# A change to a kernel

A Trainium2 kernel in raw Bass. Each change is traced through the code before it is run; then its result is given, and at the end why.

## The inputs

From the reference program:

~~~python
D_MODEL = 1024
BATCH = 1
SEQ = 256
DEPTH = 2
HEAD_DIM = 64
POOL_WIDTH = D_MODEL // 4
POOL_WINDOWS = (2, 4, 8, 16)
N_POOL_GROUPS = len(POOL_WINDOWS)
POOL_GROUP_DIM = POOL_WIDTH // N_POOL_GROUPS
CONV_WIDTH = (3 * D_MODEL) // 8
CONV_KERNEL = 31
SGU_WIDTH = D_MODEL - POOL_WIDTH - CONV_WIDTH
SGU_HEADS = SGU_WIDTH // HEAD_DIM
CHUNK = 128
D_MIX = POOL_WIDTH + CONV_WIDTH + SGU_WIDTH
D_IN = POOL_WIDTH + 2 * CONV_WIDTH + 2 * SGU_WIDTH
D_FF = ((8 * D_MODEL // 3 + 127) // 128) * 128
N_EXPERTS = 8
TOP_K = 2
D_FF_EXPERT = 7 * D_MODEL // 2
N_MOD = 6
EPS = 1e-6
CTX_LEN = 256
GRID_W = 64
HG_WIDTH = D_MODEL // 2
HG_DIM = 128
HG_HEADS = HG_WIDTH // HG_DIM
CHUNK_2 = 64
DA_WIDTH = D_MODEL // 4
DA_HEADS = 4
DA_V = DA_WIDTH // DA_HEADS
DA_QK = DA_V // 2
DA_QK_WIDTH = DA_HEADS * 2 * DA_QK
Q_BLOCK = 128
ROPE_THETA = 10000.0
ROPE_AXIS_DIM = DA_QK // 2
FT_WIDTH = D_MODEL // 4
FT_GROUPS = 4
MIX_WIDTH = HG_WIDTH + DA_WIDTH + FT_WIDTH
def setup_inputs(seed=0):
    out = dict(first_inputs(seed))
    for name, value in second_inputs(seed + 1).items():
        if name != "x":
            out[name + "_2"] = value
    return out
def setup_inputs(seed=0):
    import zlib
    import numpy as np
    out = dict(_drawn_inputs(seed))
    spreads = {}
    factors = {'conv_b': 5.903,
     'conv_ln_b': 4.011,
     'router_b': 4.011,
     'norm_g_2': 3.037,
     'hg_lb_logits_2': 8.0,
     'hg_onorm_2': 8.0,
     'da_subln_2': 8.0}
    for name, (base, spread) in spreads.items():
        noise = np.random.default_rng([zlib.crc32(name.encode()), seed]).standard_normal(out[name].shape)
        drawn = base * np.exp(spread * noise) if base else spread * noise
        out[name] = __import__('jax').numpy.asarray(drawn.astype(out[name].dtype))
    for name, factor in factors.items():
        out[name] = (out[name] * factor).astype(out[name].dtype)
    return out
~~~

## The kernel

This version passes the check below. Parts that the changes do not touch are left out, as marked.

~~~python
import math
from contextlib import ExitStack
import numpy as np
import concourse.bass as bass
from concourse import mybir
ALU = mybir.AluOpType
ACT = mybir.ActivationFunctionType
F32 = mybir.dt.float32
U8 = mybir.dt.uint8
I32 = mybir.dt.int32
AX_X = mybir.AxisListType.X
P = 128
D = 1024
KC = D // P
SEQ = 256
# ... lines 16 to 18 left out
TAPS = 31
PAD = TAPS // 2
SGU_HEADS = 6
N_MOD = 6
MODC = N_MOD * KC
FF = 2816
FFC = FF // P
GU = 256
# ... lines 27 to 29 left out
SLOTS = 4
HG = 512
HEADS = 4
# ... lines 33 to 38 left out
class Count:
    def __init__(self):
        self.n, self.k, self.per, self.it = {}, {}, {}, None
    def up(self, sem, by=1):
        s = id(sem)
        if self.it is None:
            self.n[s] = self.n.get(s, 0) + by
            return self.n[s]
        assert s in self.per, sem
        self.k[s] = self.k.get(s, 0) + by
        return self.it * self.per[s] + (self.n.get(s, 0) + self.k[s])
    def at(self, sem):
        s = id(sem)
        now = self.n.get(s, 0) + self.k.get(s, 0)
        return now if self.it is None else self.it * self.per[s] + now
    def begin(self, it, *per):
        self.it, self.per, self.k = it, {id(s): n for s, n in per}, {}
    def end(self, passes, step=1):
        for s, n in self.per.items():
            assert self.k.get(s, 0) == n * step, (self.k.get(s, 0), n)
            self.n[s] = self.n.get(s, 0) + n * passes
        self.it, self.per, self.k = None, {}, {}
MOD_GROUPS = 3
# ... lines 62 to 69 stand in the diff
    return (0,) if M < 2 else (1, 2)
FIRST_TILES = {2: [(0, 2), (0, 3), (1, 2), (0, 0), (0, 1), (1, 3), (1, 0), (1, 1)],
               3: [(b, t) for b in range(2) for t in range(4)]}
TURNED_IN = {2: {2: 0, 3: 1}, 3: {0: 2, 1: 3}}
def first_cols(L, b, t):
    return slice(0, 512) if L == 2 or t < TX else slice(256, 512) if b == 0 else slice(0, 256)
def cover_tiles(T):
    return [(0, t) for t in range(4)] if T == 4 else [(b, t) for t in range(2) for b in range(2)]
def cover_turn(T):
    return 2 if T == 4 else 1
def cover_loads(T):
    return 1 if T == 4 else 2
# ... lines 82 to 93 left out
def shape_constants():
# ... lines 95 to 108 left out
    for g, w in enumerate(POOL_WINDOWS):
        for t in range(SEQ):
            lo, hi = max(t - w // 2, 0), min(t + w // 2, SEQ)
# ... lines 112 to 138 left out
def program(nc, a, out, stages):
    ctx = ExitStack()
    with ctx:
        def sb(name, shape, dt=F32):
            return ctx.enter_context(nc.sbuf_tensor("sb_" + name, shape, dt))
        def sem(name):
            return ctx.enter_context(nc.semaphore(name))
        ring = [sb(f"weights{j}", [P, KC, 512]) for j in range(SLOTS)]
        x = sb("x", [P, 4, D])
        hT = sb("hT", [P, KC, 512])
# ... lines 149 to 160 left out
        cond = sb("cond", [P, KC, 32])
# ... lines 162 to 171 left out
        arena = sb("arena", [P, 16384])
        def view(off, *shape):
            n = int(np.prod(shape))
            names = "abcd"[:len(shape)]
            v = arena[:, off:off + n]
            if len(shape) > 1:
                v = v.rearrange(f"p ({' '.join(names)}) -> p {' '.join(names)}",
                                **{c: s for c, s in zip(names[1:], shape[1:])})
            return v
# ... lines 181 to 199 left out
        def ff_space(T):
            n = FFC * T * P
            return view(0, FFC, T * P), view(n, 2, T * P)
# ... lines 203 to 209 stand in the diff
        diag_ffn = view(9216, 2, KC, P)
        diag_moe = view(15360, KC, P)
        moe_ring = ring + [view(4096 * j, KC, 512) for j in range(3)]
        hT_flat = hT[:, :, :].rearrange("p k t -> p (k t)")
        mix_flat = mixT[:, :, :].rearrange("p k t -> p (k t)")
        def part(flat, off, *shape):
            n = int(np.prod(shape))
            names = "abcd"[:len(shape)]
            v = flat[:, off:off + n]
            if len(shape) > 1:
                v = v.rearrange(f"p ({' '.join(names)}) -> p {' '.join(names)}",
                                **{c: s for c, s in zip(names[1:], shape[1:])})
            return v
# ... lines 223 to 245 left out
        xn_flat = xn[:, :, :].rearrange("p s n -> p (s n)")
        gate_flat = gate_bc[:, :, :].rearrange("p s n -> p (s n)")
        q_dec = view(12288, 2, 2, HG)
        state = part(mix_flat, 1024, 2, HEADS, P)
        dqk = part(mix_flat, 0, 4, 512)
        bounds = cols[:, 118:134].rearrange("p (d l h) -> p d l h", d=2, l=2)
        bound_cols = sb("bound_cols", [P, 3, 2, HEADS])
# ... lines 253 to 258 stand in the diff
        fu = part(gate_flat, 1280, 512)
        k_dec = part(gate_flat, 0, 2, 2, HG)
        probs = view(14336, 2, 512)
        weights = view(15360, 2, 512)
        wT = part(mix_flat, 0, 2, 4, P)
        od_tok = part(mix_flat, 1024, 4, 256)
        od_square = part(gate_flat, 1792, 256)
# ... lines 266 to 269 left out
        psum = ctx.enter_context(nc.psum_tensor("banks", [P, 8, 512], F32))
# ... lines 271 to 279 left out
        rows_ready = sem("rows_ready")
        rows_copied = sem("rows_copied")
        mods_turned = sem("mods_turned")
        sums_linked = sem("sums_linked")
# ... lines 284 to 286 left out
        gate_ready = sem("gate_ready")
# ... lines 288 to 291 left out
        hT_act = sem("hT_act")
        hT_dve = sem("hT_dve")
        proj = sem("proj_ready")
        dve_link = sem("dve_link")
# ... lines 296 to 315 left out
        gu_done = sem("gu_done")
        silu_done = sem("silu_done")
        hb_done = sem("hb_done")
        down_done = sem("down_done")
        y_gated = sem("y_gated")
        y_squared = sem("y_squared")
        cover_turned = sem("cover_turned")
        cover_copied = sem("cover_copied")
# ... lines 324 to 351 left out
        silu_done_e = sem("expert_silu_done")
        hb_done_e = sem("expert_hb_done")
# ... lines 354 to 359 stand in the diff
            return landed if L < 2 else landed2
        def freed_of(L):
            return freed if L < 2 else freed2
# ... lines 363 to 366 left out
        def mods_of_ffn(L):
            gu, down = GU_MODS.get(L, []), DOWN_MODS.get(L, [])
            return gu + [[]] * (11 - len(gu)), down + [[]] * (6 - len(down))
# ... lines 370 to 375 stand in the diff
            return MIXER_MODS.get(L, (None, ()))
        def turned_at(M, g):
            return (144 if M == 2 and g < 2 else 0) + 48 * g
        def ff_banks(u, T):
            if T == 4:
                return psum[:, 2 * (u % 2), :], psum[:, 2 * (u % 2) + 1, :]
            return psum[:, u % 2, 0:T * P], psum[:, u % 2, T * P:2 * T * P]
# ... lines 383 to 434 left out
        def down_bank(T, n, t):
            return ((4, 5, 0, 1), (2, 3, 4, 5))[n][t] if T == 4 else 2 + 2 * n + t
# ... lines 437 to 471 left out
        DOWN = [(n, kb) for n in range(2) for kb in range(3)]
# ... lines 473 to 476 left out
        slot_k2048 = [r[:, :, :].rearrange("p k n -> p (k n)").rearrange("p (k n) -> p k n", n=2048) for r in ring]
# ... lines 478 to 480 left out
        def _(sp):
# ... lines 482 to 488 left out
            def claim(j, it=0, step=0):
                frd = freed_of(L)[j]
                sp.wait_ge(frd, it + (c.at(frd) + step + 1))
            turn = [0, 0]
            uses = {}
# ... lines 494 to 499 left out
            def plain(src):
# ... lines 501 to 503 left out
                for lo, hi in ((0, h), (h, k)):
                    sp.dma_start(ring[j][:, lo:hi, 0:src.shape[2]], src[:, lo:hi, :]).then_inc(landed_of(L)[j], 16)
                c.up(freed_of(L)[j])
            def mods(loads):
                for M, n in loads:
# ... lines 509 to 511 left out
                    for kk in range(2):
                        sp.dma_start(slot_k2048[j][:, kk, :], ada[M][:, 2 * r + kk, g * 2048:(g + 1) * 2048])\
                            .then_inc(landed_of(L)[j], 16)
                    c.up(freed_of(L)[j])
            def ffn(gate, up, down):
# ... lines 517 to 522 stand in the diff
                    c.up(freed_of(L)[j])
                    mods(with_gu[b])
                for s, (n, kb) in enumerate(DOWN):
                    plain(down[:, kb * 8:min(kb * 8 + 8, FFC), n * 512:(n + 1) * 512])
                    mods(with_down[s])
            def moe(batch):
                def expert(e):
                    for s in range(21):
# ... lines 531 to 534 left out
                        if s < 12:
                            u, quarter = divmod(s, 4)
                            for h, w in enumerate((moe_gate, moe_up)):
                                sp.dma_start(slot_wide[j][:, :, h, :],
                                             w[bass.ds(e, 1), :, 2 * quarter:2 * quarter + 2, u * D:(u + 1) * D])\
                                    .then_inc(landed_of(L)[j], 16)
                        elif s < 14:
                            half = s - 12
                            for h, w in enumerate((moe_gate, moe_up)):
                                sp.dma_start(slot_gu[j][:, :, h, :],
                                             w[bass.ds(e, 1), :, 4 * half:4 * half + 4, 3 * D:FFE])\
                                    .then_inc(landed_of(L)[j], 16)
                        else:
                            lo = 4 * (s - 14)
                            for h in range(2):
                                sp.dma_start(slot_k1024[j][:, 2 * h:2 * h + 2, :],
                                             moe_down[bass.ds(e, 1), :, lo + 2 * h:lo + 2 * h + 2, :])\
                                    .then_inc(landed_of(L)[j], 16)
# ... lines 553 to 657 left out
        def banks(lo, n=1):
# ... lines 659 to 662 left out
        def _(pe):
            c = Count()
            owed = []
            def tag(ins):
                if owed:
                    ins.then_inc(owed.pop(0), 1)
                return ins
# ... lines 670 to 672 left out
            def transpose(dst, src, n=P):
                return pe.transpose(dst, src, ident[0:n, 0:n])
# ... lines 675 to 680 left out
            def take(L):
                j, at = reserve(L)
                pe.wait_ge(landed_of(L)[j], at)
# ... lines 684 to 686 left out
            def mods_sum(L, M, g, bank):
                j, use = mod_at[M, 4 * g + 3]
                pe.wait_ge(freed_of(L)[j], use + 1)
                conds = conds_of(M)
# ... lines 691 to 697 stand in the diff
                j = take(L)
                for kk in range(2):
                    for q in range(4):
                        k = 2 * r + kk
                        mm = pe.matmul(psum[32 * q:32 * q + 32, bank, :], cond[:, k, :],
                                       slot_k2048[j][:, kk, q * 512:(q + 1) * 512], start=(k == 0), stop=(k == KC - 1))
                        if (kk, q) != (1, 3):
                            tag(mm)
                if r == 3:
                    mm.then_inc(rows_ready, 1)
# ... lines 708 to 733 left out
            def turn_tile(t, bank, src=None):
                pe.wait_ge(xn_ready, c.up(xn_ready))
                for k in range(KC):
                    tr = transpose(psum[:, bank + k // 4, (k % 4) * P:(k % 4 + 1) * P],
# ... lines 738 to 740 left out
                tr.then_inc(xn_turned, 1)
            def tile_in():
                pe.wait_ge(hT_act, c.up(hT_act))
                pe.wait_ge(hT_dve, c.up(hT_dve))
# ... lines 745 to 763 left out
            def mixer1(L):
# ... lines 765 to 776 left out
                for h in range(SGU_HEADS):
                    tr = transpose(psum[:, 2 + h // 4, (h % 4) * P:(h % 4 + 1) * P], sgu_raw[:, L * SGU_HEADS + h, :])
# ... lines 779 to 902 left out
            def mixer2(L):
# ... lines 904 to 981 left out
                for ch in range(4):
                    for t in range(W if ch < 2 else 4):
                        tr = transpose(psum[:, 2 + ch, t * P:(t + 1) * P], dqk[:, t, ch * P:(ch + 1) * P])
# ... lines 985 to 1022 left out
                def gate_part(n, lv):
# ... lines 1024 to 1026 left out
                    elif lv in of:
                        first = 2 * (len(of) * n + of.index(lv))
# ... lines 1029 to 1043 left out
                def near(d, dst, k, q):
# ... lines 1045 to 1070 left out
                def turn_keys(n, d, decayed):
# ... lines 1072 to 1074 left out
                    for h in range(HEADS):
                        tr = transpose(turn_bank(d)[:, h * P:(h + 1) * P], k_dec[:, n % 2, d, h * P:(h + 1) * P])
                    tr.then_inc(kd_turned[d], 1)
# ... lines 1078 to 1101 left out
                for t in range(W):
# ... lines 1103 to 1105 left out
                    for j in range(2):
                        tr = transpose(psum[:, 6 + t % 2, j * P:(j + 1) * P], od_tok[:, t, j * P:(j + 1) * P])
                    tr.then_inc(out_turned, 1)
# ... lines 1109 to 1135 left out
            def ffn(L, T):
                ffT, _ = ff_space(T)
                with_gu, with_down = mods_of_ffn(L)
                waiting = []
                def ride(loads):
                    for M, n in loads:
                        if on_vector(M, n):
                            skip(L)
                            continue
                        mods_load(L, n % 4, 6)
# ... lines 1146 to 1157 stand in the diff
                _, hb_tok = cover_space(T)
                hidden = c.at(hb_done)
                js = [take(L) for _ in range(cover_loads(T))]
# ... lines 1161 to 1166 stand in the diff
                        if k < KC - 1:
                            tag(mm)
                        if n == cover_turn(T) and k == 3:
                            turn_tile(T - 1, 4)
                    mm.then_inc(gu_done, 1)
                    if t == T - 1:
                        owed.append(freed_of(L)[js[b]])
# ... lines 1174 to 1179 stand in the diff
                        u = 2 * b + cc
                        n = u - first_u
                        if n < 2:
# ... lines 1183 to 1188 stand in the diff
                                mm = pe.matmul(dst, ring[j][:, k, lo:lo + P], hT[:, k, 0:T * P],
                                               start=(k == 0), stop=(k == KC - 1))
                                if k < KC - 1:
                                    tag(mm)
                        mm.then_inc(gu_done, 1)
# ... lines 1194 to 1206 stand in the diff
                    s = b - len(js)
                    if s < max(T // 2, 1):
                        if s == 0:
                            pe.wait_ge(cover_copied, c.up(cover_copied))
                        else:
                            pe.wait_ge(gate_ready, c.up(gate_ready))
                        spread(4, diag1 if L == 0 else diag_ffn[:, s, :, :])
                pe.wait_ge(gate_ready, c.up(gate_ready))
                c.up(hb_done, 4 + FFC - first_u)
                last_hidden = c.at(hb_done)
                gated = T_OUT[L]
                for s, (n, kb) in enumerate(DOWN):
                    j = take(L)
                    kn = min(8, FFC - 8 * kb)
                    if n == 0 and kb == 2:
                        pe.wait_ge(hb_done, last_hidden)
                    for t in range(T):
                        if n == 0 and kb == 0 and t == 2:
                            pe.wait_ge(hb_done, last_hidden - 1)
                        if T == 4 and n == 1 and kb == 0 and t >= 2:
                            pe.wait_ge(y_gated, gated + t - 1)
                        bank = down_bank(T, n, t)
# ... lines 1229 to 1237 left out
                        if kb == 2:
                            mm.then_inc(down_done, 1)
                        else:
                            tag(mm)
                        if t == 0:
                            turn_waiting()
# ... lines 1244 to 1277 left out
            def turn_pick():
                pe.wait_ge(chosen, c.up(chosen))
                for ab in range(2):
                    for t in range(TX):
                        tr = transpose(psum[:, 7, (2 * ab + t) * P:(2 * ab + t + 1) * P], pick_w[:, t, ab * P:(ab + 1) * P])
                tr.then_inc(pick_turned, 1)
# ... lines 1284 to 1430 left out
        YS, YR = 8, 16
# ... lines 1432 to 1437 left out
        def _(act):
            c = Count()
            def link(ins, sem=None):
                sem = sem or act_link
                ins.then_inc(sem, 1)
                act.wait_ge(sem, c.up(sem))
            def copy_rows(bank):
                act.wait_ge(rows_ready, c.up(rows_ready))
                act.activation(rows[:, :], psum[:, bank, :], ACT.Copy).then_inc(rows_copied, 1)
# ... lines 1447 to 1540 left out
            def mixer2(L):
# ... lines 1542 to 1580 left out
                for d in range(2):
                    for h in range(HEADS):
# ... lines 1583 to 1590 left out
                        if fourier_step(L, n):
                            half, f = fourier_step(L, n)
# ... lines 1593 to 1627 left out
                for n, step in enumerate(SCAN):
                    if n:
                        for d in range(2):
                            act.wait_ge(kd_turned[d], c.up(kd_turned[d]))
                            act.activation(kd_tok[:, d, :], turn_bank(d), ACT.Copy).then_inc(kd_ready[d], 1)
# ... lines 1633 to 1659 left out
                    for i in range(gates_within(n - 1, W), gates_within(n, W)):
                        act.wait_ge(proj, c.up(proj))
                        act.activation(g_tok[:, gates_before(W) + i, :], gate_bank(i), ACT.Silu).then_inc(in_copied, 1)
# ... lines 1663 to 1667 left out
                out_norm(L)
            def ffn(L, T):
# ... lines 1670 to 1678 stand in the diff
                for n in range(4):
                    if n == cover_turn(T):
                        norm_copy(L, 1, T - 1, 4)
# ... lines 1682 to 1703 stand in the diff
                    for t in range(TX):
                        x_root(t, junk_of["down"])
                    act.wait_ge(mods_ready, c.up(mods_ready))
                    for t in range(TX):
                        norm_copy(1, 0, t, (2, 4)[t])
                else:
# ... lines 1710 to 1715 stand in the diff
                        if L == 2:
                            if t >= 2:
                                norm_copy(3, 0, t - 2, 6)
                            x_root(t, junk_of[2])
            def moe(batch):
# ... lines 1721 to 1727 left out
                def expert(half, last=False):
                    for r in range(ROUNDS):
                        act.wait_ge(gu_done_e, c.up(gu_done_e))
                        w = round_of(r)[2]
                        act.activation(ex_sg[:, r % 2, 0:w], psum[:, r % 2, 0:w], ACT.Silu).then_inc(silu_done_e, 1)
# ... lines 1733 to 1751 left out
            act.activation(cond[:, :, 0:3], cond_raw[:, :, :].rearrange("p n k -> p k n"), ACT.Silu).then_inc(cond_ready, 1)
# ... lines 1753 to 1786 left out
        def _(dve):
            c = Count()
            TT = dve.tensor_tensor
            TS = dve.tensor_scalar
            STT = dve.scalar_tensor_tensor
            def link(ins, sem=None):
                sem = sem or dve_link
                ins.then_inc(sem, 1)
                dve.wait_ge(sem, c.up(sem))
            def mods_to_columns(M, groups, bank):
                for g in groups:
# ... lines 1798 to 1800 left out
                    ins = TT(at(modcol[:, M % 2, 16 * g:16 * (g + 1), :]),
                             psum[:, bank, lo:lo + 48].rearrange("p (q b s) -> p q b s", q=4, b=4),
# ... lines 1803 to 1835 stand in the diff
                    ins = STT(acol[:, L % 2, i, s, :], m[:, 8:16], 1.0, gain_cols(L, i), ALU.add, ALU.mult)
                return ins
# ... lines 1838 to 1867 left out
            def norm_copy(L, i, t, bank):
# ... lines 1869 to 1873 left out
                ins.then_inc(hT_dve, 1)
# ... lines 1875 to 1884 left out
            def gate_half(done, t, n, bank):
                dve.wait_ge(y_squared, c.up(y_squared))
                at = slice(n * 512, (n + 1) * 512)
                ins = TT(ybuf[:, t, at], psum[:, bank, :], gate_bc[:, t // TX, at], ALU.mult)
                if n:
                    link(ins)
                else:
                    ins.then_inc(y_gated, 1)
            def normed_add(t):
                inverse(YR + t)
                STT(x[:, t, :], ybuf[:, t, :], st[:, YR + t:YR + t + 1], x[:, t, :], ALU.mult, ALU.add).then_inc(x_ready, 1)
                c.up(x_ready)
            def out_norm(L):
                dve.wait_ge(gate_ready, c.up(gate_ready, max(T_OUT[L] // 2, 1)))
                for t in range(T_OUT[L]):
                    step = gated_add if L < 2 else gate_half
# ... lines 1901 to 1979 left out
            def mixer2(L):
# ... lines 1981 to 2031 left out
                four = lambda ap: ap.rearrange("p (h n) -> p h n", h=HEADS)
# ... lines 2033 to 2080 left out
                near = lambda ap: ap.rearrange("p (h n) -> p h n", h=HEADS)
# ... lines 2082 to 2095 left out
                def level(n, d, lv):
# ... lines 2097 to 2119 left out
                    if want and lv >= STRIP_LEVEL:
# ... lines 2121 to 2130 left out
                        dve.copy_predicated(s, mask, near(ps[:, 0:P])).then_inc(level_put[d], 1)
# ... lines 2132 to 2179 left out
                    diagonal(diag_ffn[:, s, :, :], L, 1, s)
                out_norm(L)
# ... lines 2182 to 2192 stand in the diff
                        link(TT(bound_tmp, lo, hi, ALU.max))
                        TT(lo, lo, bound_tmp, ALU.subtract)
                        TT(hi, hi, bound_tmp, ALU.subtract).then_inc(bounds_exp_in, 1)
                    else:
                        dve.wait_ge(bounds_exp, 1)
                        link(TT(bound_tmp, lo, hi, ALU.add))
                        link(dve.reciprocal(bound_tmp, bound_tmp))
                        link(TT(one_less_bound, lo, bound_tmp, ALU.mult))
                        link(TS(lower_bound, one_less_bound, -1.0, 1.0, ALU.mult, ALU.add))
                def vector_mods(i, which):
# ... lines 2203 to 2231 stand in the diff
                        normed_add(t)
# ... lines 2233 to 2239 left out
            def route():
# ... lines 2241 to 2255 left out
                TT(R0(DIFF), rt[:, TOP, :, 1:2], rt[:, TOP, :, 0:1], ALU.subtract).then_inc(route_exp_in, 1)
# ... lines 2257 to 2264 left out
                TT(R(SEL), R(SEL1), R(SEL2), ALU.add).then_inc(selected, 1)
# ... lines 2266 to 2276 left out
            def route_flag():
                dve.wait_ge(counted, c.up(counted))
                link(dve.reduce_max(rt[:, W1, 0, 1:2], psum[:, 1, 0:E_], AX_X))
                TS(flag[:, :], rt[:, W1, 0, 1:2], float(CAP), None, ALU.is_gt).then_inc(routed, 1)
# ... lines 2281 to 2454 left out
~~~

## The check

Each version is built for the chip and then run in the instruction-level simulator with its race detector on. The run must end, and the outputs must be finite and agree with the reference within bounds. A version can fail by a data race, a semaphore race, a deadlock, NaN or inf, wrong values, a read of memory that it has not written, or a refusal by the build. The simulator fills memory that was never written with NaN and refuses most reads of bytes that still belong to an earlier tile.

## Change 1, to the kernel above

~~~diff
--- before.py
+++ after.py
@@ -62,8 +62,10 @@
 MIXER_MODS = {0: (0, (1, 2)), 1: (2, (2,))}
 GU_MODS = {0: [[], [(1, 0), (1, 1)], [(1, 2)], [(1, 3), (2, 4)], [(1, 4)], [(1, 5), (2, 5)], [(1, 6)], [(1, 7), (2, 6)],
                [(1, 8)], [(1, 9), (2, 7)], [(1, 10), (1, 11)]],
-           2: [[(3, n)] for n in range(11)]}
-DOWN_MODS = {0: [[(2, n)] for n in range(4)], 2: [[(3, 11)]]}
+           2: [[(3, 0)], [], [(3, 1)], [], [(3, 2)], [], [(3, 3)], [(3, 4)], [(3, 5)], [], [(3, 6)]]}
+DOWN_MODS = {0: [[(2, n)] for n in range(4)], 2: [[(3, n)] for n in range(7, 12)]}
+SUM_STEPS = {2: {6: (3, 0), 11: (3, 1), 15: (3, 2)}}
+PAIRS = 20
 def on_vector(M, n):
     return M in (1, 3) or (M == 2 and n < 4)
 def conds_of(M):
@@ -203,7 +205,9 @@
         def cover_space(T):
             return view(14 * T * P, 4, GU), view(14 * T * P + 4 * GU, 4, GU)
         ybuf = view(12288, 4, D)
-        def mod_sums(L, i):
+        def mod_sums(L, i, g=0):
+            if (L, g) == (2, 2):
+                return mix_flat[:, 2048 * i:2048 * (i + 1)]
             return mix_flat[:, 2048 * i:2048 * (i + 1)] if L == 0 else view(12288 + 2048 * i, 2048)
         diag1 = view(7552, KC, P)
         diag_mix = view(0, 2, KC, P)
@@ -253,6 +257,13 @@
         bound_tmp, one_less_bound, lower_bound = (bound_cols[:, i, :, :] for i in range(3))
         dqkT = part(xn_flat, 0, 4, 512)
         o_square = part(xn_flat, 1024, 2, HG)
+        pair_tmp = view(11264, 4, 2 * P)
+        tok_sums = {1: part(mix_flat, 0, 4, 2 * P), 2: part(mix_flat, KC * P, 4, 2 * P), 4: part(mix_flat, 2 * KC * P, 4, 2 * P),
+                    3: hT[:, 0:4, 2 * P:4 * P]}
+        def weight_sum(p, i):
+            if p % 2 == 0:
+                return part(*((mix_flat, 3072), (mix_flat, 3584), (xn_flat, 0))[i], 4, P)
+            return part(xn_flat, 512 * (i + 1), 4, P)
         near_scores = part(xn_flat, 1024, 2, 2, P)
         dft_tok = part(gate_flat, 0, TX, 512)
         dft_ch = part(gate_flat, 1024, 2, P)
@@ -354,6 +365,10 @@
         ff_ready_e = sem("expert_ff_ready")
         moe_link = sem("moe_link")
         y_added = sem("y_added")
+        pair_copied = sem("pair_copied")
+        pair_added = sem("pair_added")
+        weight_sums_made = sem("weight_sums_made")
+        tok_sums_made = sem("tok_sums_made")
         landed2 = [sem(f"second_landed{j}") for j in range(SLOTS)]
         freed2 = [sem(f"second_freed{j}") for j in range(SLOTS)]
         def landed_of(L):
@@ -370,6 +385,11 @@
         def mods_of_step(L, i):
             return sum(mods_of_ffn(L), [])[i]
         mod_at, summed_at = {}, {}
+        gu_at, filled_at, hidden_at, gu_before = {}, {}, {}, {}
+        def groups_after(L, i):
+            if L in SUM_STEPS:
+                return [SUM_STEPS[L][i]] if i in SUM_STEPS[L] else []
+            return [(M, n // 4) for M, n in (mods_of_step(L, i - 1) if i else ()) if on_vector(M, n) and n % 4 == 3]
         def sum_bank(L, i):
             return 6 if L == 2 else 2 if i < 11 else 0
         def mods_of_mixer(L):
@@ -517,6 +537,7 @@
                 with_gu, with_down = mods_of_ffn(L)
                 for b in range(11):
                     j = next_slot()
+                    gu_at[L, b] = j, uses[int(L >= 2), j]
                     claim(j)
                     sp.dma_start(ring[j][:, :, 0:GU], gate[:, :, b * GU:(b + 1) * GU]).then_inc(landed_of(L)[j], 16)
                     sp.dma_start(ring[j][:, :, GU:512], up[:, :, b * GU:(b + 1) * GU]).then_inc(landed_of(L)[j], 16)
@@ -691,7 +712,7 @@
                 for i, cn in enumerate(conds):
                     for q in range(4):
                         mm = pe.matmul(psum[32 * q:32 * q + 32, bank, :], sum_sel[:, cn, :],
-                                       mod_sums(L, i)[:, q * 512:(q + 1) * 512], start=(i == 0), stop=(i == len(conds) - 1))
+                                       mod_sums(L, i, g)[:, q * 512:(q + 1) * 512], start=(i == 0), stop=(i == len(conds) - 1))
                 mm.then_inc(rows_ready, 1)
                 summed_at[M, g] = c.up(rows_ready)
             def mods_load(L, r, bank):
@@ -1146,12 +1167,11 @@
                         if n % 4 == 3:
                             waiting.append((M, n // 4))
                 def sum_up(i):
-                    for M, n in mods_of_step(L, i - 1):
-                        if on_vector(M, n) and n % 4 == 3:
-                            if L == 0 and i >= 11:
-                                pe.wait_ge(hb_done, last_hidden)
-                            mods_sum(L, M, n // 4, sum_bank(L, i))
-                            waiting.append((M, n // 4))
+                    for M, g in groups_after(L, i):
+                        if L == 0 and i >= 11:
+                            pe.wait_ge(hb_done, last_hidden)
+                        mods_sum(L, M, g, sum_bank(L, i))
+                        waiting.append((M, g))
                 def turn_waiting():
                     while waiting:
                         mods_turn(*waiting.pop(0), 7)
@@ -1161,6 +1181,7 @@
                 for n, (b, t) in enumerate(cover_tiles(T)):
                     if t == T - 1 and b == 0:
                         tile_in()
+                        filled_at[L] = c.at(hT_act)
                     for k in range(KC):
                         mm = pe.matmul(psum[:, n, :], hT[:, k, t * P:(t + 1) * P], ring[js[b]][:, k, :],
                                        start=(k == 0), stop=(k == KC - 1))
@@ -1174,6 +1195,43 @@
                 for loads in with_gu[:len(js)]:
                     ride(loads)
                 first_u = 2 * len(js)
+                hidden_at[L] = hidden
+                def turn_cover():
+                    pe.wait_ge(hb_done, hidden + 4)
+                    for at, (first, t) in enumerate(cover_tiles(T)):
+                        for h in range(2):
+                            lo = (2 * first + h) * T * P + t * P
+                            tr = transpose(psum[:, 4 + lo // 512, lo % 512:lo % 512 + P],
+                                           hb_tok[:, at, h * P:(h + 1) * P])
+                    tr.then_inc(cover_turned, 1)
+                def pair_products(p, j, cc):
+                    gate, up = ([ring[j][:, k, h * GU + cc * P:h * GU + (cc + 1) * P] for k in range(KC)] for h in range(2))
+                    lo, hi = slice(0, 2 * P), slice(2 * P, 4 * P)
+                    near, far = 2 * (p % 2), 2 * (p % 2) + 1
+                    def product(bank, half, weights, tokens, start=False):
+                        for k in range(4):
+                            mm = pe.matmul(psum[:, bank, half], weights[k], tokens[k], start=(start and k == 0), stop=(k == 3),
+                                           skip_group_check=not start)
+                            if k < 3:
+                                tag(mm)
+                        return mm
+                    tokens = lambda k0, at: [hT[:, k0 + k, at] for k in range(4)]
+                    summed = lambda n: [tok_sums[n][:, k, :] for k in range(4)]
+                    mixed = lambda n: [weight_sum(p, n)[:, k, :] for k in range(4)]
+                    product(near, lo, gate[0:4], tokens(0, lo), True).then_inc(gu_done, 1)
+                    pe.wait_ge(weight_sums_made, 4 * (p + 1))
+                    if p == 0:
+                        pe.wait_ge(tok_sums_made, 4)
+                    tag(product(far, lo, mixed(0), summed(1), True))
+                    product(far, hi, up[0:4], summed(3)).then_inc(gu_done, 1)
+                    if p == 0:
+                        turn_cover()
+                    pe.wait_ge(pair_copied, 2 * p + 1)
+                    tag(product(near, hi, mixed(1), summed(2)))
+                    product(near, lo, gate[4:8], tokens(4, lo)).then_inc(gu_done, 1)
+                    pe.wait_ge(pair_added, 2 * p + 1)
+                    tag(product(far, lo, mixed(2), tokens(4, hi)))
+                    product(far, hi, up[4:8], summed(4)).then_inc(gu_done, 1)
                 for b in range(len(js), 11):
                     j = take(L)
                     for cc in range(2):
@@ -1183,6 +1241,11 @@
                             pe.wait_ge(hb_done, hidden + (2 * n + 2 if T == 4 else n + 1))
                         else:
                             pe.wait_ge(hb_done, hidden + 4 + n - 1)
+                        if T == 4:
+                            pair_products(n, j, cc)
+                            if cc == 0:
+                                turn_waiting()
+                            continue
                         for half, dst in enumerate(ff_banks(u, T)):
                             lo = half * GU + cc * P
                             for k in range(KC):
@@ -1194,13 +1257,7 @@
                         if cc == 0:
                             turn_waiting()
                         if n == 0:
-                            pe.wait_ge(hb_done, hidden + 4)
-                            for at, (first, t) in enumerate(cover_tiles(T)):
-                                for h in range(2):
-                                    lo = (2 * first + h) * T * P + t * P
-                                    tr = transpose(psum[:, 4 + lo // 512, lo % 512:lo % 512 + P],
-                                                   hb_tok[:, at, h * P:(h + 1) * P])
-                            tr.then_inc(cover_turned, 1)
+                            turn_cover()
                     owed.append(freed_of(L)[j])
                     sum_up(b)
                     ride(with_gu[b])
@@ -1670,9 +1727,8 @@
                 ffT, sg = ff_space(T)
                 sg_tok, _ = cover_space(T)
                 def copy_groups(i):
-                    for M, n in mods_of_step(L, i - 1) if i else ():
-                        if on_vector(M, n) and n % 4 == 3:
-                            copy_rows(sum_bank(L, i))
+                    for _ in groups_after(L, i):
+                        copy_rows(sum_bank(L, i))
                     for M, n in mods_of_step(L, i):
                         if not on_vector(M, n) and n % 4 == 3:
                             copy_rows(6)
@@ -1682,22 +1738,43 @@
                     act.wait_ge(gu_done, c.up(gu_done))
                     act.activation(sg_tok[:, n, :], psum[:, n, 0:GU], ACT.Silu).then_inc(silu_done, 1)
                 loads = cover_loads(T)
+                def copy_cover():
+                    act.wait_ge(cover_turned, c.up(cover_turned))
+                    act.activation(arena[:, 0:1024], psum[:, 4:6, :].rearrange("p b n -> p (b n)"), ACT.Copy)\
+                        .then_inc(cover_copied, 1)
+                def pair_silu(p):
+                    near, far = psum[:, 2 * (p % 2), 0:2 * P], psum[:, 2 * (p % 2) + 1, 0:2 * P]
+                    act.wait_ge(gu_done, c.up(gu_done))
+                    if p:
+                        act.wait_ge(hb_done, hidden_at[L] + 4 + p)
+                    act.activation(pair_tmp[:, 0, :], near, ACT.Copy).then_inc(pair_copied, 1)
+                    act.wait_ge(gu_done, c.up(gu_done))
+                    act.activation(pair_tmp[:, 1, :], far, ACT.Copy).then_inc(pair_copied, 1)
+                    if p == 0:
+                        copy_cover()
+                    act.wait_ge(gu_done, c.up(gu_done))
+                    act.activation(pair_tmp[:, 3, :], near, ACT.Silu).then_inc(silu_done, 1)
+                    act.wait_ge(pair_added, 2 * p + 2)
+                    act.activation(pair_tmp[:, 2, :], pair_tmp[:, 2, :], ACT.Silu).then_inc(silu_done, 1)
+                    c.up(gu_done)
+                gu_before[L] = c.at(gu_done)
                 for b in range(11):
                     if (L, b) == (2, 7):
                         act.wait_ge(bounds_exp_in, 1)
                         logits_of = cols[:, 118:134]
                         act.activation(logits_of, logits_of, ACT.Exp).then_inc(bounds_exp, 1)
-                    for u in (2 * b, 2 * b + 1) if b >= loads else ():
+                    if T == 4:
+                        for p in (2 * (b - loads), 2 * (b - loads) + 1) if b >= loads else ():
+                            pair_silu(p)
+                    for u in (2 * b, 2 * b + 1) if b >= loads and T < 4 else ():
                         act.wait_ge(gu_done, c.up(gu_done))
                         act.activation(sg[:, u % 2, :], ff_banks(u, T)[0], ACT.Silu).then_inc(silu_done, 1)
-                    if b == loads:
-                        act.wait_ge(cover_turned, c.up(cover_turned))
-                        act.activation(arena[:, 0:1024], psum[:, 4:6, :].rearrange("p b n -> p (b n)"), ACT.Copy)\
-                            .then_inc(cover_copied, 1)
+                    if b == loads and T < 4:
+                        copy_cover()
                     copy_groups(b)
                     if 0 <= b - loads < max(T // 2, 1):
                         copy_gate(b - loads, 4)
-                for s in range(len(DOWN)):
+                for s in range(1 if L == 2 else len(DOWN)):
                     copy_groups(11 + s)
                 if L == 0:
                     c.up(down_done, 4)
@@ -1710,6 +1787,8 @@
                     for t in range(T):
                         y_square(down_done, t, 0, down_bank(T, 0, t))
                     if L == 2:
+                        for s in range(1, len(DOWN)):
+                            copy_groups(11 + s)
                         act.wait_ge(mods_ready, c.up(mods_ready))
                     for t in range(T):
                         y_square(down_done, t, 1, down_bank(T, 1, t))
@@ -1803,33 +1882,39 @@
                              at(bias.to_broadcast((P, 16, 3))), ALU.add)
                 link(ins)
             last_load = [None]
-            def mods_half(L, M, n, kk):
+            def mods_begin(L, M, n):
                 g, r = divmod(n, 4)
                 j, use = mod_at[M, n]
+                dve.wait_ge(landed_of(L)[j], 32 * use)
+                if last_load[0] is not None:
+                    given_back, at, last_group = last_load[0]
+                    dve.wait_ge(given_back, at)
+                    if r == 0 and (L, g) != (2, 2):
+                        dve.wait_ge(rows_ready, summed_at[last_group])
+                last_load[0] = freed_of(L)[j], use + 1, (M, g)
+            def mods_part(L, M, n, kk, i, h):
+                g, r = divmod(n, 4)
+                j, use = mod_at[M, n]
+                conds = conds_of(M)
+                at = slice(1024 * h, 1024 * (h + 1))
+                acc, w, by = mod_sums(L, i, g)[:, at], slot_k2048[j][:, kk, at], cond[:, 2 * r + kk, conds[i]:conds[i] + 1]
+                if r == kk == 0:
+                    ins = TS(acc, w, by, None, ALU.mult)
+                else:
+                    if kk:
+                        dve.wait_ge(sums_linked, c.at(sums_linked) - (2 * len(conds) - 1))
+                    ins = STT(acc, w, by, acc, ALU.mult, ALU.add)
+                if kk and (i, h) == (len(conds) - 1, 1):
+                    ins.then_inc(freed_of(L)[j], 1)
+                else:
+                    ins.then_inc(sums_linked, 1)
+                    c.up(sums_linked)
+            def mods_half(L, M, n, kk):
                 if kk == 0:
-                    dve.wait_ge(landed_of(L)[j], 32 * use)
-                    if last_load[0] is not None:
-                        given_back, at, last_group = last_load[0]
-                        dve.wait_ge(given_back, at)
-                        if r == 0:
-                            dve.wait_ge(rows_ready, summed_at[last_group])
-                    last_load[0] = freed_of(L)[j], use + 1, (M, g)
-                conds = conds_of(M)
-                for i, cn in enumerate(conds):
+                    mods_begin(L, M, n)
+                for i in range(len(conds_of(M))):
                     for h in range(2):
-                        at = slice(1024 * h, 1024 * (h + 1))
-                        acc, w, by = mod_sums(L, i)[:, at], slot_k2048[j][:, kk, at], cond[:, 2 * r + kk, cn:cn + 1]
-                        if r == kk == 0:
-                            ins = TS(acc, w, by, None, ALU.mult)
-                        else:
-                            if kk:
-                                dve.wait_ge(sums_linked, c.at(sums_linked) - (2 * len(conds) - 1))
-                            ins = STT(acc, w, by, acc, ALU.mult, ALU.add)
-                        if kk and (i, h) == (len(conds) - 1, 1):
-                            ins.then_inc(freed_of(L)[j], 1)
-                        else:
-                            ins.then_inc(sums_linked, 1)
-                            c.up(sums_linked)
+                        mods_part(L, M, n, kk, i, h)
             def scale_columns(L, i):
                 for s in range(1 if L < 2 else 2):
                     m = modcol[:, L % 2, 24 * i:24 * i + 24, cond_of(L, s)]
@@ -2182,11 +2267,70 @@
             def ffn(L, T):
                 ffT, sg = ff_space(T)
                 sg_tok, hb_tok = cover_space(T)
+                def token_sums():
+                    dve.wait_ge(hT_act, filled_at[L])
+                    dve.wait_ge(hT_dve, filled_at[L])
+                    at = lambda k0, t: hT[:, k0:k0 + 4, 2 * P * t:2 * P * (t + 1)]
+                    TT(tok_sums[1], at(0, 1), at(0, 0), ALU.subtract).then_inc(tok_sums_made, 1)
+                    dve.wait_ge(tok_sums_made, 1)
+                    TT(tok_sums[2], at(4, 1), tok_sums[1], ALU.subtract).then_inc(tok_sums_made, 1)
+                    dve.wait_ge(tok_sums_made, 2)
+                    TT(tok_sums[4], at(4, 0), tok_sums[2], ALU.subtract).then_inc(tok_sums_made, 1)
+                def weight_sums(p):
+                    j, use = gu_at[L, cover_loads(T) + p // 2]
+                    if p % 2 == 0:
+                        dve.wait_ge(landed_of(L)[j], 32 * use)
+                    at = lambda k0, h: ring[j][:, k0:k0 + 4, h * GU + p % 2 * P:h * GU + (p % 2 + 1) * P]
+                    one, two, four = (weight_sum(p, n) for n in range(3))
+                    TT(one, at(0, 1), at(4, 1), ALU.add).then_inc(weight_sums_made, 1)
+                    TT(at(0, 1), at(0, 0), at(0, 1), ALU.subtract).then_inc(weight_sums_made, 1)
+                    dve.wait_ge(weight_sums_made, 4 * p + 1)
+                    TT(two, one, at(0, 0), ALU.subtract).then_inc(weight_sums_made, 1)
+                    dve.wait_ge(weight_sums_made, 4 * p + 3)
+                    TT(four, at(4, 0), two, ALU.subtract).then_inc(weight_sums_made, 1)
+                def mods_between(p, which):
+                    steps = [8 * (p // 3) + 3 * (p % 3) + n for n in range((3, 3, 2)[p % 3])] if p < 12 else \
+                        [32 + 3 * (p - 12) + n for n in range(3)]
+                    for n in steps[which]:
+                        load, at = divmod(n, 8)
+                        if at == 0:
+                            mods_begin(L, 3, load)
+                        mods_part(L, 3, load, at // 4, at // 2 % 2, at % 2)
+                def pair_sums(p):
+                    if p in (10, 14):
+                        lower_bounds((10, 14).index(p))
+                    near, far = psum[:, 2 * (p % 2), :], psum[:, 2 * (p % 2) + 1, :]
+                    lo, hi = slice(0, 2 * P), slice(2 * P, 4 * P)
+                    q, cross, second, first = (pair_tmp[:, n, :] for n in range(4))
+                    mods_between(p, slice(0, 2))
+                    dve.wait_ge(pair_copied, 2 * p + 2)
+                    TT(cross, cross, far[:, hi], ALU.add).then_inc(pair_added, 1)
+                    if p + 1 < PAIRS:
+                        weight_sums(p + 1)
+                    dve.wait_ge(gu_done, gu_before[L] + 4 * p + 3)
+                    TT(q, q, near[:, hi], ALU.add).then_inc(dve_link, 1)
+                    q_made = c.up(dve_link)
+                    mods_between(p, slice(2, None))
+                    dve.wait_ge(gu_done, gu_before[L] + 4 * p + 4)
+                    dve.wait_ge(dve_link, q_made)
+                    dve.wait_ge(pair_added, 2 * p + 1)
+                    TT(second, q, far[:, lo], ALU.add).then_inc(pair_added, 1)
+                    TT(cross, cross, q, ALU.add)
+                    link(TT(q, q, far[:, hi], ALU.add))
+                    dve.wait_ge(silu_done, c.up(silu_done))
+                    TT(ffT[:, 2 + p, lo], first, q, ALU.mult)
+                    dve.wait_ge(silu_done, c.up(silu_done))
+                    TT(ffT[:, 2 + p, hi], second, cross, ALU.mult).then_inc(hb_done, 1)
                 for n in range(4):
                     if n == cover_turn(T):
                         norm_copy(L, 1, T - 1, 4)
                     dve.wait_ge(silu_done, c.up(silu_done))
                     TT(hb_tok[:, n, :], sg_tok[:, n, :], psum[:, n, GU:2 * GU], ALU.mult).then_inc(hb_done, 1)
+                    if T == 4 and n == 2:
+                        token_sums()
+                        weight_sums(0)
+                if T == 4:
+                    TT(tok_sums[3], hT[:, 4:8, 2 * P:4 * P], hT[:, 0:4, 2 * P:4 * P], ALU.subtract).then_inc(tok_sums_made, 1)
                 def lower_bounds(step):
                     lo, hi = bounds[:, :, 0, :], bounds[:, :, 1, :]
                     if step == 0:
@@ -2203,29 +2347,42 @@
                     for M, n in [at for at in mods_of_step(L, i) if on_vector(*at)][which]:
                         for kk in range(2):
                             mods_half(L, M, n, kk)
-                vector_mods(cover_loads(T) - 1, slice(0, 1))
-                for u in range(2 * cover_loads(T), FFC):
-                    if L == 2 and u in (12, 16):
-                        lower_bounds((12, 16).index(u))
-                    dve.wait_ge(silu_done, c.up(silu_done))
-                    TT(ffT[:, u, :], sg[:, u % 2, :], ff_banks(u, T)[1], ALU.mult).then_inc(hb_done, 1)
-                    if u % 2 == 0:
-                        vector_mods(u // 2 - 1, slice(1, None))
-                    elif u < FFC - 1:
-                        vector_mods(u // 2, slice(0, 1))
-                for i in range(10, 11 + len(DOWN)):
-                    vector_mods(i, slice(None))
+                if T == 4:
+                    for p in range(PAIRS):
+                        pair_sums(p)
+                    for i in range(11, 14):
+                        vector_mods(i, slice(None))
+                else:
+                    vector_mods(cover_loads(T) - 1, slice(0, 1))
+                    for u in range(2 * cover_loads(T), FFC):
+                        if L == 2 and u in (12, 16):
+                            lower_bounds((12, 16).index(u))
+                        dve.wait_ge(silu_done, c.up(silu_done))
+                        TT(ffT[:, u, :], sg[:, u % 2, :], ff_banks(u, T)[1], ALU.mult).then_inc(hb_done, 1)
+                        if u % 2 == 0:
+                            vector_mods(u // 2 - 1, slice(1, None))
+                        elif u < FFC - 1:
+                            vector_mods(u // 2, slice(0, 1))
+                    for i in range(10, 11 + len(DOWN)):
+                        vector_mods(i, slice(None))
                 groups = [(M, n // 4) for loads in sum(mods_of_ffn(L), []) for M, n in loads if n % 4 == 3]
+                if L == 2:
+                    dve.wait_ge(gate_ready, c.up(gate_ready, T // 2))
+                    for t in range(T):
+                        gate_half(down_done, t, 0, down_bank(T, 0, t))
+                    for i in (14, 15):
+                        vector_mods(i, slice(None))
                 if groups:
                     dve.wait_ge(mods_turned, c.up(mods_turned, len(groups)))
                 for M in sorted({M for M, _ in groups}):
                     mods_to_columns(M, [g for m, g in groups if m == M], 7)
                 if groups:
                     layer_columns(L + 1)
-                dve.wait_ge(gate_ready, c.up(gate_ready, max(T // 2, 1)))
                 step = gated_add if L < 2 else gate_half
-                for t in range(T):
-                    step(down_done, t, 0, down_bank(T, 0, t))
+                if L != 2:
+                    dve.wait_ge(gate_ready, c.up(gate_ready, max(T // 2, 1)))
+                    for t in range(T):
+                        step(down_done, t, 0, down_bank(T, 0, t))
                 for t in range(T):
                     step(down_done, t, 1, down_bank(T, 1, t))
                     if L >= 2:
~~~

### Trace

1. Hunks in order.
- `GU_MODS[2]`, `DOWN_MODS[2]`, `SUM_STEPS`, `PAIRS`: loads (3,0..6) move among the gate/up blocks, (3,7..11) among the down steps; the sums move to steps 6, 11, 15.
- `mod_sums`: group 2 of L=2 goes to `mix_flat`.
- `pair_tmp` (arena 11264..12288), `tok_sums` (`mix_flat` 0..3072, `hT` k 0:4 columns 256:512), `weight_sum` (`mix_flat` 3072..4096, `xn_flat` 0..2048).
- Four semaphores; dictionaries passed between engines; `groups_after`.
- SP records `gu_at`.
- PE: `sum_up`, `filled_at`, `turn_cover`, `pair_products` on banks 0..3.
- ACT: `copy_groups`, `copy_cover`, `pair_silu`, later `copy_groups` at L=2.
- DVE: `mods_begin`/`mods_part`, `token_sums`, `weight_sums`, `pair_sums`, reordered tail.

2. Algebra. Let A = [[G0,G1],[U0,U1]] by k halves and B = [[X0lo,X0hi],[X1lo,X1hi]]. `one`=U0+U1, the in-place `at(0,1)`=G0-U0, `two`=one-G0, `four`=G1-two. Tokens: t1=X0hi-X0lo, t2=X1hi-t1, t4=X1lo-t2, t3=X1hi-X0hi. Near lo = P1 then P1+P2, the gate's lo half. Near hi = P6. Far lo = P5 then P5+P3. Far hi = P7 then P7+U1·t4, and t4 is the negative of Winograd's T4, so the sign is right. DVE: `q`=P1+P6; `second`=q+P5+P3 (gate hi); `cross`=P5+P7+q (up hi); `q`+far hi (up lo). `first*q` and `second*cross` are then correct.

3. Accumulation bits. Does near hi lack a start? P1's `start` clears the whole 2 KiB bank's bits and sets only columns 0..255, so `mixed(1)` at k=0 overwrites and adds afterwards; far hi likewise after far lo's start. The Trainium skill's PSUM page states exactly this bank-wide clear. P2 has no start and adds to P1, as wanted. `skip_group_check` covers the reopened groups.

4. PE against the readers, p=0. `gu_done` 1 lets ACT copy near lo; PE writes far meanwhile. `pair_copied, 2*p+1` guards the next near writes. DVE reads far hi after `pair_copied, 2*p+2`; PE writes far again only after `pair_added, 2*p+1`. p=0 waits `hidden+2` (cover tiles 0 and 1, banks 0,1), p=1 `hidden+4`, p=2 `hidden+5`, which is pair 0's `hb_done`. p=19 waits for pair 17. The total is 4+20=24, matching `4 + FFC - first_u`.

5. Bank reads. After `gu_done` 4p+3, ACT does Silu on near lo and DVE adds near hi. What orders these two reads? Nothing printed: DVE waits for `gu_done`, not `silu_done`. The bytes are disjoint and both are reads, so no value changes in a memory-race sense. The skill's PSUM page does list ScalarE-read with VectorE-read of one bank and quadrant as a collision on the chip. Whether the simulator's detector counts two reads is not printed; this stays as the main risk.

6. DVE chains. `one` increments to 4p+1, the difference to 4p+2, `two` waits 4p+1, `four` waits 4p+3. PE waits 4(p+1). `q_made` is waited for before `q` is read; `pair_added` 2p+1 covers `cross`; `link` follows the last `q`. ACT consumes three `gu_done` waits plus one `c.up`, four per pair, and `gu_before` is taken after the four covers.

7. Buffer reuse. `weight_sums(p+1)` overwrites the set of pair p-1; `pair_sums(p-1)` waited for `gu_done` 4(p-1)+4, so PE is finished with it. The ring's in-place write is ordered before release, because PE waited on `weight_sums_made` before finishing the block. `pair_tmp` reuse is held by ACT's `hidden_at[L] + 4 + p`, and on DVE by its wait for `pair_copied`, which follows that. t3 overwrites X0hi after the fourth `silu_done`, so all cover matmuls have read it; t1's earlier read on DVE was waited for with `tok_sums_made`, and no pair product uses X0hi. `xn_flat` is written only after `filled_at`, which follows the last transposes.

8. Extents: `pair_tmp` ends at 12288, where the sums start. Even weight sums end at 4096, inside the `mix_flat` range already used by L=0's second condition; odd ones end at 2048, the extent `dqkT` has.

9. Modulation steps. p=0: 0,1,2; p=2: 6,7; p=11: 30,31; p=12: 32..34; p=19: 53..55. That is 56 pieces, loads 0..6. The `kk` wait excludes the last three increments, leaving the same piece four back. Each load begins by waiting for the previous load's release.

10. Ring deadlock, SP order b0,m0,b1,b2,m1,b3,b4,m2,b5,b6,m3,b7,m4,b8,m5,b9,b10,m6,d0,m7,..., taken cyclically. b3 reuses m0 (finished in p=2; wanted in `pair_sums(3)`). b7 reuses m2 (finished p=8; wanted in 11). b8 reuses b6, released by the first tag of p=12; wanted in `pair_sums(13)`. b10 reuses m4 (finished p=14; wanted in 17). m6 reuses b8, released in p=16; wanted in 17. At `sum_up(6)` PE waits for m3, finished by DVE in p=11, whose products were already issued. m4 then waits for that sum. No cycle.

11. Down tail. m7's work needs no later PE work; `sum_up(11)` follows it. `ybuf` overlaps group 1's sums at 12288: may `gate_half` overwrite them early? ACT waits for `rows_ready` in `copy_groups(11)` before `y_square`, and DVE waits for `y_squared`. Group 2 is in `mix_flat`, first written after p=19's products, so skipping its `rows_ready` wait is safe. m11 needs d4's slot, released by the third n=0 block's successor at t=0, before any `y_gated` wait. Bounds: exp input at p=10, ACT at b=7, result at p=14. The junk target of `y_square` is among omitted lines.

12. L=0: `groups_after` gives the old groups and `mods_half` the same sequence; the T<4 branches keep their waits.

13. Weighing: no printed order is missing for conflicting data, the algebra closes, and the slots close. The riskiest new access is DVE's near-hi read beside ACT's near-lo Silu; reuse of that bank is closed by `pe.wait_ge(hb_done, hidden + 4 + n - 1)`. The forecast is a pass, with a bank conflict as the alternative.

Verdict before the run: it passes the check (chance of passing: 68 in 100).

### Result

The version failed with a data race.

~~~text
PsumBankConflict: PSUM bank conflict (core 0): Activation READ(banks) and the earlier DVE READ(banks) both use PSUM bank 0, partitions 0-31, and nothing orders them: the earlier instruction is DVE instruction #1272 and engine Activation is only synchronized with DVE instructions through #1264.
Prior Instruction I-19175 : DVE TensorTensor wait:S[gu_done]>=29 out=[dt.float32@sb_arena_set+11264:[[16384, 128], [1, 256]]] in=[dt.float32@sb_arena_set+11264:[[16384, 128], [1, 256]], dt.float32@banks_set+256:[[4096, 128], [1, 256]]] op=AluOpType.add  update:S[dve_link]++1
Current Instruction I-15558 : ACT Activation wait:S[gu_done]>=29 out=[dt.float32@sb_arena_set+12032:[[16384, 128], [1, 256]]] in=[dt.float32@banks_set:[[4096, 128], [1, 256]], 0, 1, 0] func=ActivationFunctionType.Silu  update:S[silu_done]++1
~~~

## Trying a fix

Step 5 found it: at p=0, Activation's Silu on near lo and DVE's add on near hi both wait only for `gu_done` 29, so their bank 0 reads are unordered, #1272 against #1264. DVE must wait for that Silu's `silu_done` first, as the cover products do.

~~~diff
--- before.py
+++ after.py
@@ -2309,4 +2309,5 @@
                         weight_sums(p + 1)
                     dve.wait_ge(gu_done, gu_before[L] + 4 * p + 3)
+                    dve.wait_ge(silu_done, c.up(silu_done))
                     TT(q, q, near[:, hi], ALU.add).then_inc(dve_link, 1)
                     q_made = c.up(dve_link)
@@ -2318,5 +2319,4 @@
                     TT(cross, cross, q, ALU.add)
                     link(TT(q, q, far[:, hi], ALU.add))
-                    dve.wait_ge(silu_done, c.up(silu_done))
                     TT(ffT[:, 2 + p, lo], first, q, ALU.mult)
                     dve.wait_ge(silu_done, c.up(silu_done))
~~~

The first Silu now finishes before DVE reads near hi, and `silu_done` still counts two per pair. That Silu needs `gu_done` 4p+3 and, at p=0, `copy_cover`; neither waits for later DVE work of the pair, so no cycle arises. Far reads are already ordered by `pair_copied`. The remaining risk is a hidden fault in the down tail, where group 2's sums in `mix_flat` may meet the unprinted `y_square` junk target. Chance of passing: 73 in 100.

The patched version passed the check.

The run confirms that waiting for the first Silu before reading near hi clears the conflict, and that the two waits per pair still match; the patched version was not run on a chip. In the message #1272 is DVE's add, and #1264 is not the Activation read but the last DVE instruction with which Activation is synchronized. The patch cures the fault. The add can no longer overlap that Silu, an overlap the bank forbids. The retained `gu_done` wait is now redundant, since the Silu waits for the same level. The forecast's junk-target risk was a guess at left-out lines, and no such fault appeared.

## Why change 1 failed

The rule that decides the case is applied in the check's message and stated by the Trainium skill's PSUM page: two engines that access one bank in the same quadrant need an order, even for reads of disjoint columns. Before the change, the `silu_done` wait ahead of each product kept DVE's read of the up product behind ACT's read of the gate product; after the cover tiles, `ff_banks` at T=4 even put the two in different banks.

The conflict also matters on the chip when the reads overlap. That page measured ScalarE-read with VectorE-read raising `PSUM_COLLISION` on 20/20 executes, with mostly wrong data read.

The trace in hindsight. Step 5 found the exact pair and kept it as the main risk, but weighed it too lightly: "The bytes are disjoint and both are reads, so no value changes in a memory-race sense." It left open whether the check counts two reads, and the verdict was still a pass. Step 13 then wrote "no printed order is missing for conflicting data", against step 5's own "Nothing printed".

The printed code pointed the other way. The cover loop and the T<4 loop both put `dve.wait_ge(silu_done, c.up(silu_done))` before a DVE read of PSUM. The change put a new read, `near[:, hi]`, ahead of that wait.

Step 11 has a slip as well. With the cyclic slots that step 10 assumed, the order d0, m7, d1, m8, d2, m9, d3, m10, d4, m11 gives m11 the slot of m9, not "d4's slot".

The patched version passed, so the check shows no second fault.

To carry over. When a change puts a VectorE read of PSUM ahead of its wait on ScalarE, look for a ScalarE access to the same bank and quadrant that nothing else orders against it, such as one released by the same semaphore level. Two reads of disjoint columns still need an order.
